# A change to a kernel

A Trainium2 kernel in raw Bass for eight cores. Each change is traced through the code before it is run; then its result is given, and at the end why.

## The reference

~~~python
import jax, jax.numpy as jnp
from jax import lax
import numpy as np
D_MODEL = 1024
BATCH = 8
SEQ = 2048
DEPTH = 2
DEC_BATCH = 128
DEC_SEQ = 1
PAST_LEN = 16384
PAGE_SIZE = 128
N_MIXERS = 2
N_POOL_LAYERS = (DEPTH + N_MIXERS - 1) // N_MIXERS
N_CONV_LAYERS = DEPTH // N_MIXERS
POOL_WINDOWS = (2, 4, 8, 16)
N_POOL_GROUPS = len(POOL_WINDOWS)
POOL_GROUP = D_MODEL // N_POOL_GROUPS
POOL_STATE = max(POOL_WINDOWS) - 1
CONV_WIDTH = 3
CONV_STATE = CONV_WIDTH - 1
D_CONV = D_MODEL
D_FF = 4 * D_MODEL
N_MEM = 256
MEM_HEADS = 4
MEM_HEAD_DIM = D_MODEL // MEM_HEADS
EPS = 1e-6
kernel_name = "hybrid_pool_shortconv_memxattn_step"
def rmsnorm(x, g):
    xf = x.astype(jnp.float32)
    y = xf * lax.rsqrt(jnp.mean(xf * xf, axis=-1, keepdims=True) + EPS)
    return (y * g.astype(jnp.float32)).astype(x.dtype)
def pool_mixer(u, prev, start_pos, w_pool, scale):
    b, t, d = u.shape
    ext = jnp.concatenate([prev, u], axis=1)
    c = jnp.cumsum(ext.astype(jnp.float32), axis=1)
    c = jnp.pad(c, ((0, 0), (1, 0), (0, 0)))
    end = c[:, POOL_STATE + 1:POOL_STATE + 1 + t]
    pos = start_pos + jnp.arange(t)
    means = []
    for g, w in enumerate(POOL_WINDOWS):
        sl = slice(g * POOL_GROUP, (g + 1) * POOL_GROUP)
        begin = c[:, POOL_STATE + 1 - w:POOL_STATE + 1 - w + t, sl]
        cnt = jnp.minimum(pos + 1, w).astype(jnp.float32)[None, :, None]
        means.append((end[..., sl] - begin) / cnt)
    pooled = jnp.concatenate(means, axis=-1) - u.astype(jnp.float32)
    pooled = pooled.reshape(b, t, N_POOL_GROUPS, POOL_GROUP).astype(u.dtype)
    y = jnp.einsum('btgc,gce->btge', pooled, w_pool).reshape(b, t, d)
    return y * scale, ext[:, -POOL_STATE:]
def conv_mixer(u, prev, w_in, w_conv, w_out):
    t = u.shape[1]
    bch = jnp.einsum('btd,de->bte', u, w_in)
    gate_b, gate_c, h = jnp.split(bch, 3, axis=-1)
    ext = jnp.concatenate([prev, gate_c * h], axis=1)
    conv = ext[:, 0:t] * w_conv[0]
    for k in range(1, CONV_WIDTH):
        conv = conv + ext[:, k:k + t] * w_conv[k]
    y = jnp.einsum('bte,ed->btd', gate_b * conv, w_out)
    return y, ext[:, -CONV_STATE:]
def mem_kv(mem, g_mem, w_kv):
    b, n, _ = mem.shape
    kv = jnp.einsum('bnd,de->bne', rmsnorm(mem, g_mem), w_kv)
    k, v = jnp.split(kv, 2, axis=-1)
    return (k.reshape(b, n, MEM_HEADS, MEM_HEAD_DIM), v.reshape(b, n, MEM_HEADS, MEM_HEAD_DIM))
def mem_attend(u, k, v, w_q, w_o):
    b, t, d = u.shape
    q = jnp.einsum('btd,de->bte', u, w_q).reshape(b, t, MEM_HEADS, MEM_HEAD_DIM)
    s = jnp.einsum('bthd,bnhd->bhtn', q, k).astype(jnp.float32) * (MEM_HEAD_DIM ** -0.5)
    p = jax.nn.softmax(s, axis=-1).astype(v.dtype)
    o = jnp.einsum('bhtn,bnhd->bthd', p, v).reshape(b, t, d)
    return jnp.einsum('btd,de->bte', o, w_o)
def sq_relu_mlp(u, w_up, w_down):
    h = jax.nn.relu(jnp.einsum('btd,df->btf', u, w_up))
    return jnp.einsum('btf,fd->btd', h * h, w_down)
def trunk(x, pool_prev, conv_prev, mem_k, mem_v, start_pos,
          g_mix, g_attn, g_ffn, g_final, w_pool, pool_scale,
          w_conv_in, w_conv, w_conv_out, w_q, w_o, w_up, w_down):
    new_pool, new_conv = [], []
    for i in range(DEPTH):
        j = i // N_MIXERS
        u = rmsnorm(x, g_mix[i])
        if i % N_MIXERS == 0:
            y, st = pool_mixer(u, pool_prev[j], start_pos, w_pool[j], pool_scale[j])
            new_pool.append(st)
        else:
            y, st = conv_mixer(u, conv_prev[j], w_conv_in[j], w_conv[j], w_conv_out[j])
            new_conv.append(st)
        x = x + y
        x = x + mem_attend(rmsnorm(x, g_attn[i]), mem_k[i], mem_v[i], w_q[i], w_o[i])
        x = x + sq_relu_mlp(rmsnorm(x, g_ffn[i]), w_up[i], w_down[i])
    return rmsnorm(x, g_final), jnp.stack(new_pool), jnp.stack(new_conv)
def setup_inputs(seed: int = 0) -> dict:
    key = jax.random.key(seed)
    ks = jax.random.split(key, 24)
    f32 = jnp.float32
    nrm = lambda k, shape, s: jax.random.normal(k, shape, f32) * s
    gain = lambda k, shape: 1.0 + 0.05 * jax.random.normal(k, shape, f32)
    mem_shape = (DEPTH, DEC_BATCH, N_MEM, MEM_HEADS, MEM_HEAD_DIM)
    return {
        "x_prompt": nrm(ks[0], (BATCH, SEQ, D_MODEL), 1.0),
        "x_sample": nrm(ks[1], (DEC_BATCH, DEC_SEQ, D_MODEL), 1.0),
        "state_pool": nrm(ks[2], (N_POOL_LAYERS, DEC_BATCH, POOL_STATE, D_MODEL), 1.0),
        "state_conv": nrm(ks[3], (N_CONV_LAYERS, DEC_BATCH, CONV_STATE, D_CONV), 1.0),
        "cache_mem_k": nrm(ks[4], mem_shape, 1.0),
        "cache_mem_v": nrm(ks[5], mem_shape, 1.0),
        "mem_prompt": nrm(ks[6], (BATCH, N_MEM, D_MODEL), 1.0),
        "g_mix": gain(ks[7], (DEPTH, D_MODEL)),
        "g_attn": gain(ks[8], (DEPTH, D_MODEL)),
        "g_mem": gain(ks[9], (DEPTH, D_MODEL)),
        "g_ffn": gain(ks[10], (DEPTH, D_MODEL)),
        "g_final": gain(ks[11], (D_MODEL,)),
        "w_pool": nrm(ks[12], (N_POOL_LAYERS, N_POOL_GROUPS, POOL_GROUP, POOL_GROUP), POOL_GROUP ** -0.5),
        "pool_scale": 0.5 + 0.1 * jax.random.normal(ks[13], (N_POOL_LAYERS, D_MODEL), f32),
        "w_conv_in": nrm(ks[14], (N_CONV_LAYERS, D_MODEL, 3 * D_CONV), D_MODEL ** -0.5),
        "w_conv": nrm(ks[15], (N_CONV_LAYERS, CONV_WIDTH, D_CONV), CONV_WIDTH ** -0.5),
        "w_conv_out": nrm(ks[16], (N_CONV_LAYERS, D_CONV, D_MODEL), D_CONV ** -0.5),
        "w_q": nrm(ks[17], (DEPTH, D_MODEL, D_MODEL), D_MODEL ** -0.5),
        "w_kv": nrm(ks[18], (DEPTH, D_MODEL, 2 * D_MODEL), D_MODEL ** -0.5),
        "w_o": nrm(ks[19], (DEPTH, D_MODEL, D_MODEL), D_MODEL ** -0.5),
        "w_up": nrm(ks[20], (DEPTH, D_MODEL, D_FF), D_MODEL ** -0.5),
        "w_down": nrm(ks[21], (DEPTH, D_FF, D_MODEL), D_FF ** -0.5),
    }
def reference(x_prompt, x_sample, state_pool, state_conv, cache_mem_k, cache_mem_v, mem_prompt,
              g_mix, g_attn, g_mem, g_ffn, g_final, w_pool, pool_scale,
              w_conv_in, w_conv, w_conv_out, w_q, w_kv, w_o, w_up, w_down):
    kvs = [mem_kv(mem_prompt, g_mem[i], w_kv[i]) for i in range(DEPTH)]
    mem_k_prompt = jnp.stack([kv[0] for kv in kvs])
    mem_v_prompt = jnp.stack([kv[1] for kv in kvs])
    b = x_prompt.shape[0]
    pool0 = jnp.zeros((N_POOL_LAYERS, b, POOL_STATE, D_MODEL), x_prompt.dtype)
    conv0 = jnp.zeros((N_CONV_LAYERS, b, CONV_STATE, D_CONV), x_prompt.dtype)
    y_prompt, new_pool_prompt, new_conv_prompt = trunk(
        x_prompt, pool0, conv0, mem_k_prompt, mem_v_prompt, 0,
        g_mix, g_attn, g_ffn, g_final, w_pool, pool_scale,
        w_conv_in, w_conv, w_conv_out, w_q, w_o, w_up, w_down)
    y_sample, new_pool_sample, new_conv_sample = trunk(
        x_sample, state_pool, state_conv, cache_mem_k, cache_mem_v, PAST_LEN,
        g_mix, g_attn, g_ffn, g_final, w_pool, pool_scale,
        w_conv_in, w_conv, w_conv_out, w_q, w_o, w_up, w_down)
    return (y_prompt, y_sample, new_pool_prompt, new_conv_prompt, mem_k_prompt, mem_v_prompt,
            new_pool_sample, new_conv_sample)
~~~

## The kernel

This version passes the check below. Parts that the changes do not touch are left out, as marked.

~~~python
import contextlib
from bisect import bisect_right
import numpy as np
import concourse.bass as bass
import concourse.mybir as mybir
from concourse.bass_utils import run_bass_kernel_spmd
F32 = mybir.dt.float32
BF16 = mybir.dt.bfloat16
AF = mybir.ActivationFunctionType
ALU = mybir.AluOpType
AX = mybir.AxisListType
PE, ACT, DVE, POOL, SP = "pe", "act", "dve", "pool", "sp"
# ... lines 13 to 22 left out
TILES = [(0, 416, 416, 0), (416, 416, 416, 0), (832, 416, 416, 0), (1248, 416, 416, 0), (1664, 400, 384, 16)]
NT = len(TILES)
TW = 416
# ... lines 26 to 28 left out
TAIL = 128
POOL_WINDOWS = (2, 4, 8, 16)
N_ATT_S = (7, 8)
class V:
    __slots__ = ("ap", "ivs", "excl")
    def __init__(self, ap, ivs, excl=False):
        self.ap, self.ivs, self.excl = ap, ivs, excl
# ... lines 36 to 45 left out
class Tracker:
# ... lines 47 to 56 left out
    def access(self, lo, hi, op, write, deps):
        i = self._split(lo)
        j = self._split(hi)
        for s in self.segs[i:j]:
            if s.w is not None and not (write and (s.rc or s.rd)):
# ... lines 62 to 71 left out
class Prog:
# ... lines 73 to 77 left out
    def add(self, eng, kind, fn, reads, writes, chan=None, after=()):
        op = Op()
        op.eng, op.kind, op.fn, op.chan = eng, kind, fn, chan
# ... lines 81 to 83 left out
        for v in reads:
            for lo, hi in v.ivs:
                self.tr.access(lo, hi, op, v.excl, deps)
        for v in writes:
            for lo, hi in v.ivs:
# ... lines 89 to 114 left out
def build_program():
# ... lines 116 to 152 left out
    PS = es.enter_context(nc.psum_tensor("PS", [128, 8, 512], F32))
    def DV(ap):
        return V(ap, [])
    class T:
        def __init__(self, off, dt, shape):
# ... lines 158 to 168 left out
            elif len(shape) == 3:
# ... lines 170 to 176 left out
        def __call__(self, *idx, p=None):
            idx = list(idx) + [slice(None)] * (len(self.shape) - len(idx))
            rng = []
            for i, d in zip(idx, self.shape):
                if isinstance(i, int):
                    rng.append((i, i + 1))
                else:
                    a = 0 if i.start is None else i.start
                    b = d if i.stop is None else i.stop
                    assert 0 <= a < b <= d, (idx, self.shape)
                    rng.append((a, b))
            key = (slice(None) if p is None else slice(p[0], p[1]),) + tuple(idx)
# ... lines 189 to 192 left out
            ivs = []
            def rec(dim, base):
                if dim == k - 1:
# ... lines 196 to 198 left out
                    ivs.append((self.off + lo * self.esz, self.off + hi * self.esz))
# ... lines 200 to 203 left out
            return V(ap, ivs)
    def sl(a, b):
        return slice(a, b)
    def PSv(bank, a, b, m=128):
        return V(PS[0:m, bank, a:b], [(PSB + bank * 2048, PSB + (bank + 1) * 2048)], excl=True)
    def PSr(bank, pat, m=128, **kw):
        return V(PS[0:m, bank, :].rearrange(pat, **kw), [(PSB + bank * 2048, PSB + (bank + 1) * 2048)], excl=True)
    def PSr2(bank):
        return V(PS[:, bank, 0:NCH * NS].rearrange("p (c b) -> p c b", c=NCH), PSv(bank, 0, 1).ivs, True)
    bank_ctr = [0]
    bank_mod = [7]
    def nxt():
        b = bank_ctr[0] % bank_mod[0]
        bank_ctr[0] += 1
        return b
    top = [0]
    def palloc(dt, shape):
        t = T(top[0], dt, shape)
# ... lines 222 to 225 left out
    U3 = [palloc(BF16, [NCH, TW]) for _ in range(NT)]
# ... lines 227 to 230 left out
    ONESB = palloc(BF16, [128])
# ... lines 232 to 236 left out
    OB = T(QS.off, BF16, [256])
# ... lines 238 to 243 left out
    class Scratch:
        def __init__(self, at=SCR0):
            self.top = at
        def alloc(self, dt, shape):
            t = T(self.top, dt, shape)
# ... lines 249 to 254 left out
    def mmx(out, lhsT, rhs, start, stop, is_transpose=False):
        P.add(PE, "c", lambda e, o=out.ap, l=lhsT.ap, r=rhs.ap: e.matmul(out=o, lhsT=l, rhs=r, start=start, stop=stop,
                                                                   is_transpose=is_transpose, skip_group_check=True),
              [lhsT, rhs], [out])
    def tp(out, in_, ident):
        P.add(PE, "c", lambda e, o=out.ap, i=in_.ap, d=ident.ap: e.transpose(out=o, in_=i, identity=d), [in_, ident], [out])
    def dot(out, in0, in1, acc):
        P.add(DVE, "c", lambda e, o=out.ap, a=in0.ap, b=in1.ap, c=acc.ap: e.scalar_tensor_tensor(
            out=o, in0=a, scalar=1.0, in1=b, op0=ALU.mult, op1=ALU.mult, accum_out=c), [in0, in1], [acc])
# ... lines 264 to 267 left out
    def act(out, in_, func, scale=1.0, bias=0.0):
        rd = [in_]
        sc = scale
        if isinstance(scale, V):
            rd.append(scale)
            sc = scale.ap
        P.add(ACT, "c", lambda e, o=out.ap, i=in_.ap: e.activation(out=o, in_=i, func=func, bias=bias, scale=sc), rd, [out])
    def stt(out, in0, scalar, in1, op0, op1, eng=DVE):
        rd = [in0, in1]
        sc = scalar
        if isinstance(scalar, V):
# ... lines 279 to 282 left out
    def tt(out, in0, in1, op, eng=DVE):
        P.add(eng, "c", lambda e, o=out.ap, a=in0.ap, b=in1.ap: e.tensor_tensor(out=o, in0=a, in1=b, op=op), [in0, in1], [out])
    def tsc(out, in0, s1, op0, eng=DVE):
        rd = [in0]
        sc = s1
        if isinstance(s1, V):
# ... lines 289 to 291 left out
    def cp(out, in_, eng=DVE):
        if eng == ACT:
            P.add(ACT, "c", lambda e, o=out.ap, i=in_.ap: e.copy(out=o, in_=i), [in_], [out])
        else:
            P.add(eng, "c", lambda e, o=out.ap, i=in_.ap: e.tensor_copy(out=o, in_=i), [in_], [out])
    def red(out, in_, eng=DVE):
        P.add(eng, "c", lambda e, o=out.ap, i=in_.ap: e.tensor_reduce(out=o, in_=i, axis=AX.X, op=ALU.add), [in_], [out])
    def memset(out, val, eng=DVE):
        P.add(eng, "c", lambda e, o=out.ap: e.memset(o, val), [], [out])
    def dma(q, out, in_, chan, after=()):
# ... lines 302 to 323 left out
    def claim(name, at=None):
        i = slot_free.pop(0) if at is None else at
        if at is not None:
# ... lines 327 to 332 left out
    USLOT = [T(U3OFF + i * NCH * D * 2, BF16, [NCH, D]) for i in range(2)]
# ... lines 334 to 336 left out
    def load(name, at=None):
# ... lines 338 to 340 left out
    def load_slowly(name):
        pieces.extend((name, kc) for kc in range(NCH))
# ... lines 343 to 351 left out
    memset(ONESB(), 1.0)
    memset(HALO(), 0.0)
    BUF = [T(SCRB + i * NCH * TW * 2, BF16, [NCH, TW]) for i in range(4)]
# ... lines 355 to 363 left out
    def norm_p(ti, U, RSTD, n=None):
        n = n or TILES[ti][1]
        bk = nxt()
        for i in range(2):
            for h in range(4):
                mmx(V(PS[32 * h:32 * h + 32, bk, 0:n], PSv(bk, 0, 1).ivs, True), ONESB(sl(0, 32)), U(4 * i + h, sl(0, n)), i == 0, i == 1)
        hi, lo = [T(RSTD.off + i * n * 2, BF16, [n]) for i in range(2)]
        cp(hi(), PSv(bk, 0, n), eng=ACT)
        tt(lo(), PSv(bk, 0, n), hi(), ALU.subtract)
    def norm_r(ti, U, RSTD, n=None):
        n = n or TILES[ti][1]
        bk = nxt()
        for i in range(2):
            mm(PSv(bk, 0, n), ONESB(), T(RSTD.off + i * n * 2, BF16, [n])(), i == 0, i == 1)
        act(PSv(bk, 0, n), PSv(bk, 0, n), AF.Ln, scale=1.0 / (32 * D), bias=EPS)
        act(RSTD(sl(0, n)), PSv(bk, 0, n), AF.Exp, scale=-0.5)
    def norm_s(ti, grow, U, RSTD, n=None, cs=range(NCH)):
        c0 = TILES[ti][0]
        n = n or TILES[ti][1]
        for c in cs:
            stt(U(c, sl(0, n)), X(c, sl(c0, c0 + n)), G(c, sl(grow, grow + 1)), RSTD(sl(0, n)), ALU.mult, ALU.mult)
# ... lines 385 to 387 left out
    def project(Wt, memn, dst, st, od, k, chan):
        bk = nxt()
# ... lines 390 to 393 left out
        cp(st(), PSv(bk, 0, 2 * NMEM), eng=ACT)
        cp(dst, V(st.ap.rearrange("p (j n) -> p j n", j=2), st().ivs), eng=DVE)
        dma(SP, DV(od[2 * k * 128:(2 * k + 2) * 128, :].rearrange("(j p) n -> p j n", p=128)),
            V(st.ap.rearrange("p (j n) -> p j n", j=2), st().ivs), chan)
    def prelude():
# ... lines 399 to 407 left out
        assert su.top <= U3OFF + U3_BYTES - TW * 4
        GV2 = T(ST[0].off, F32, [D])
        b1, b3 = Scratch(BUF[1].off), Scratch(BUF[3].off)
        XSR, UCB = b1.alloc(F32, [D]), b1.alloc(BF16, [D])
        UF = T(BUF[2].off, F32, [D])
        SCB = T(BUF[3].off, F32, [4, 256])
        STB = [b3.alloc(BF16, [D]) for _ in range(2)]
        UTM += [b3.alloc(BF16, [D]), T(BUF[2].off + UF.nbytes, BF16, [D])]
        PLS = b3.alloc(BF16, [NCH, NS])
        assert b3.top <= BUF[3].off + BUF[3].nbytes and b1.top <= BUF[1].off + BUF[1].nbytes
        STAT = T(SCRB + 4 * NCH * TW * 2, F32, [3, 20])
# ... lines 419 to 421 left out
        XB = XB[0:2] + [T(BUF[i].off, F32, [D]) for i in range(3)] + XB[2:4]
# ... lines 423 to 428 left out
        MEMN1 = T(GBC.off, BF16, [NCH, NMEM])
# ... lines 430 to 438 left out
        def rstd(i, p=None):
            act(st_(1, i, p), st_(0, i, p), AF.Ln, scale=1.0 / D, bias=EPS)
            act(st_(2, i, p), st_(1, i, p), AF.Exp, scale=-0.5)
        memset(STAT(), 1.0)
        act(st_(0, 19), st_(0, 18), AF.Exp)
# ... lines 444 to 456 left out
        cp(IDB(), IDF())
        def gains():
            bk = nxt()
            for c in range(NCH):
                tp(PSv(bk, c * 16, c * 16 + NGV), GV2(sl(c * 128, (c + 1) * 128), p=(0, NGV)), V(IDF.ap[0:NGV, 0:NGV], IDF().ivs))
            cp(G(sl(0, NCH), sl(0, NGV)), V(PS[:, bk, 0:128].rearrange("p (c r) -> p c r", c=NCH)[:, :, 0:NGV], PSv(bk, 0, 1).ivs, True))
        def poolw():
            for cc in range(2):
                for g in range(4):
                    stt(WP(cc, g), WPF[cc](g), G(2 * g + cc, sl(R_MIX, R_MIX + 1)), SCB(g), ALU.mult, ALU.mult)
        def weights():
            dma(POOL, SK(), DV(wsrc_sq(wsrc["wk0"])), f"w{slot_of['wk0']}", after=(P.last[ACT],))
        def poolws():
            for cc in range(2):
                tt(WPS(cc), WPF[cc](), SCB(), ALU.mult, eng=POOL)
# ... lines 472 to 474 left out
        def stA(tb):
# ... lines 476 to 478 left out
            tsc(u(), xrow(tb), st_(2, tb), ALU.mult)
        def last_rows():
            tb = 15
            pr = (96, 128)
            stt(UF(p=pr), XB[tb % NXB](p=pr), st_(2, tb, pr), GBC(p=pr), ALU.mult, ALU.mult)
            dma(SP, DV(npp_d), UF(p=(113, 128)), "uf")
        def stB(tb):
            bks = [nxt(), nxt()]
            utm, prev = UTM[tb % 4], UTM[(tb - 1) % 4]
            for c in range(NCH):
                wi = c // 2
                cs = sl(c * 128, (c + 1) * 128)
                bk, o = bks[c // 4], (c % 4) * 128
                b0 = wi * 160
                if tb == 0:
                    mmx(PSv(bk, o + 16, o + 128), utm(cs), BANDS(sl(b0 + 16, b0 + 128)), c % 4 == 0, True)
                    mmx(PSv(bk, o, o + 16), utm(cs), BANDS(sl(b0 + 144, b0 + 160)), False, True)
                else:
                    mmx(PSv(bk, o, o + 128), utm(cs), BANDS(sl(b0, b0 + 128)), c % 4 == 0, False)
                    mmx(PSv(bk, o, o + 16), prev(cs), BANDS(sl(b0 + 128, b0 + 144)), False, True)
            for half in range(2):
                cp(PLB[tb % 2](sl(half * 4, half * 4 + 4)), PSr(bks[half], "p (j t) -> p j t", j=4), eng=(ACT if half and tb % 2 else DVE))
        def stC(tb):
            bks = [nxt(), nxt()]
            pl = PLB[tb % 2]
            for half in range(2):
                for c in range(half * 4, half * 4 + 4):
                    mmx(PSv(bks[half], (c % 4) * 128, (c % 4 + 1) * 128), XB[tb % NXB](sl(c * 128, (c + 1) * 128)), IDF(),
                        c % 4 == 0, False, is_transpose=True)
                for g in range(half * 2, half * 2 + 2):
                    for j in range(2):
                        ec = 2 * g + j
                        out = PSv(bks[half], (ec % 4) * 128, (ec % 4 + 1) * 128)
                        for cc in range(2):
                            mmx(out, WP(cc, g, sl(j * 128, (j + 1) * 128)), pl(2 * g + cc), False, cc == 1)
                cp(X(sl(half * 4, half * 4 + 4), sl(tb * 128, (tb + 1) * 128)),
                   PSr(bks[half], "p (j t) -> p j t", j=4), eng=(ACT if half == 0 else DVE))
# ... lines 516 to 523 left out
        def mem_stats():
            for nb in range(2):
                sumsq(SQJ(), MR[nb](), st_(0, 16 + nb))
                rstd(16 + nb)
                tsc(MR[nb](), MR[nb](), st_(2, 16 + nb), ALU.mult)
        def mem_turn(half):
            bks = [nxt(), nxt()]
            for i in range(2):
                for j in range(2):
                    c = 4 * half + 2 * i + j
                    for nb in range(2):
                        tp(PSv(bks[i], j * 256 + nb * 128, j * 256 + (nb + 1) * 128), MR[nb](sl(c * 128, (c + 1) * 128)), IDF())
            for i in range(2):
                for j in range(2):
                    c = 4 * half + 2 * i + j
                    act(MEMN(c), PSv(bks[i], j * 256, (j + 1) * 256), AF.Copy, scale=G(c, sl(R_MEM, R_MEM + 1)))
                for j in range(2):
                    c = 4 * half + 2 * (1 - i) + j
                    tsc(MEMN1(c), PSv(bks[1 - i], j * 256, (j + 1) * 256), G(c, sl(R_MEM + 1, R_MEM + 2)), ALU.mult)
            if half == 1:
                spill.append(dma(SP, DV(memn_d), V(MEMN1.ap.rearrange("p c n -> p (c n)"), MEMN1().ivs), "spill"))
# ... lines 545 to 549 left out
        def wq_turn(dc):
            wt = WQT[dc % 2]
            for half in range(2):
                bk = nxt()
# ... lines 554 to 556 left out
                cp(wt(sl(half * 4, half * 4 + 4)), PSr(bk, "p (j t) -> p j t", j=4), eng=evac_eng())
        def foldk(dc):
            wt = WQT[dc % 2]
            for hp in range(2):
                bk = nxt()
# ... lines 562 to 565 left out
                cp(SQK(dc, sl(hp * 512, (hp + 1) * 512)), PSv(bk, 0, 512), eng=evac_eng())
        def foldv(h, nb):
            for half in range(2):
                bk = nxt()
# ... lines 570 to 572 left out
                cp(W("vwo0")(2 * h + nb, sl(half * 512, (half + 1) * 512)), PSv(bk, 0, 512), eng=evac_eng())
        P16 = (0, NS)
        def samples_a():
            bk = nxt()
            for c in range(NCH):
                tp(PSv(bk, c * 16, c * 16 + 16), XSR(sl(c * 128, (c + 1) * 128), p=P16), V(IDF.ap[0:NS, 0:NS], IDF().ivs))
            cp(X(sl(0, NCH), sl(SEQ, NTOK)), V(PS[:, bk, 0:128].rearrange("p (c r) -> p c r", c=NCH), PSv(bk, 0, 1).ivs, True))
            sumsq(UCB(p=P16), XSR(p=P16), st_(0, 18, P16))
            rstd(18, P16)
            stt(XSR(p=P16), XSR(p=P16), st_(2, 18, P16), GBC(p=P16), ALU.mult, ALU.mult)
            cp(UCB(p=P16), XSR(p=P16))
            dma(SP, DV(nps_d[:, 14, :]), XSR(p=P16), "ucf")
        def samples_b():
            bk = nxt()
# ... lines 587 to 593 left out
            cp(PLS(), V(PS[:, bk, 0:128].rearrange("p (c b) -> p c b", c=NCH), PSv(bk, 0, 1).ivs, True), eng=ACT)
        def samples_c():
            bk = nxt()
            for g in range(4):
                for j in range(2):
                    ec = 2 * g + j
                    for cc in range(2):
                        mm(PSv(bk, ec * 16, ec * 16 + 16), WPS(cc, g, sl(j * 128, (j + 1) * 128)), PLS(2 * g + cc), cc == 0, cc == 1)
            xv = X(sl(0, NCH), sl(SEQ, NTOK))
            tt(xv, V(PS[:, bk, 0:128].rearrange("p (c b) -> p c b", c=NCH), PSv(bk, 0, 1).ivs, True), xv, ALU.add)
# ... lines 604 to 641 left out
        late.extend(lambda k=k: kv("wv0", mv_d, k) for k in range(4))
        late.extend(lambda h=h, nb=nb: foldv(h, nb) for h in range(4) for nb in range(2))
    RSTDE = T(U3OFF + U3_BYTES - TW * 4, F32, [TW])
    RSTDQ = T(QS.off, F32, [TW])
# ... lines 646 to 648 left out
    def kv1_fill():
        TRK = T(BUF[1].off, BF16, [NCH, NMEM])
        TRV = [T(BUF[1].off + TRK.nbytes, BF16, [4, NMEM]), T(QS.off, BF16, [4, NMEM])]
# ... lines 652 to 654 left out
        def begin():
# ... lines 656 to 660 left out
            dma(SP, V(n.ap.rearrange("p c n -> p (c n)"), n().ivs), DV(memn_d), "memn", after=tuple(spill))
        def kv(name, od, dst, k):
            project(W(name), mem["n"], dst[k // 2](sl(k % 2 * 2, k % 2 * 2 + 2)), mem["st"][k % 2], od[1], k, f"kst{k % 2}")
        def foldk(dc):
            for hp in range(2):
                bk = nxt()
# ... lines 667 to 670 left out
                cp(W("wqk1")(dc, sl(hp * 512, (hp + 1) * 512)), PSv(bk, 0, 512), eng=evac_eng())
        def foldv(h, nb):
            for half in range(2):
                bk = nxt()
# ... lines 675 to 678 left out
                cp(W("vwo1")(2 * h + nb, sl(half * 512, (half + 1) * 512)), PSv(bk, 0, 512), eng=evac_eng())
# ... lines 680 to 685 left out
        trk = [T(TRK.off + hf * 4 * NMEM * 2, BF16, [4, NMEM]) for hf in range(2)]
# ... lines 687 to 694 left out
        def mid_k():
            free("kvx")
            claim("wqk1")
        items.append(mid_k)
# ... lines 699 to 714 left out
    def conv_begin():
        bank_mod[0] = 8
        s2 = Scratch(claim("convx").off)
        conv["gate"] = [s2.alloc(BF16, [NCH, TW]), BUF[2]]
        conv["ch"] = [s2.alloc(F32, [2 + TW]) for _ in range(2)]
# ... lines 720 to 724 left out
        conv["gc"] = [g.alloc(F32, [TW]) for _ in range(2)]
        conv["acc"] = [g.alloc(F32, [TW]) for _ in range(2)]
# ... lines 727 to 730 left out
    def conv_state2():
        STG, SCT = conv["stg"], conv["sct"]
        bk = nxt()
        for c in range(NCH):
            tp(PSv(bk, c * 32, (c + 1) * 32), STG(sl(c * 128, (c + 1) * 128), p=(0, 32)), V(IDF.ap[0:32, 0:32], IDF().ivs))
        cp(SCT(), V(PS[:, bk, 0:256].rearrange("p (c b j) -> p c b j", c=NCH, b=NS), PSv(bk, 0, 1).ivs, True))
    def conv_in(ti, mid):
        c0, n, npmt, ns = TILES[ti]
        last = ti == NT - 1
# ... lines 740 to 742 left out
        for c in range(NCH):
            k = c % 2
            bb, bc_, bh = nxt(), nxt(), nxt()
# ... lines 746 to 748 left out
            cp(GC[k](sl(0, n)), PSv(bc_, 0, n), eng=ACT)
            cp(CH[k](sl(0, 2)), HALO(c))
            tt(CH[k](sl(2, 2 + n)), PSv(bh, 0, n), GC[k](sl(0, n)), ALU.mult)
            act(ACC[k](sl(0, n)), CH[k](sl(2, 2 + n)), AF.Copy, scale=G(c, sl(R_WCONV + 2, R_WCONV + 3)))
            stt(ACC[k](sl(0, npmt)), CH[k](sl(1, 1 + npmt)), G(c, sl(R_WCONV + 1, R_WCONV + 2)), ACC[k](sl(0, npmt)),
                ALU.mult, ALU.add)
            stt(ACC[k](sl(0, npmt)), CH[k](sl(0, npmt)), G(c, sl(R_WCONV + 0, R_WCONV + 1)), ACC[k](sl(0, npmt)),
                ALU.mult, ALU.add)
            if last:
                for j in range(2):
                    stt(ACC[k](sl(npmt, n)), SCT(c, sl(0, NS), 1 - j), G(c, sl(R_WCONV + 1 - j, R_WCONV + 2 - j)),
                        ACC[k](sl(npmt, n)), ALU.mult, ALU.add)
                cp(conv["nc"](c), CH[k](sl(npmt, npmt + 2 + NS)))
            else:
                cp(HALO(c), CH[k](sl(npmt, npmt + 2)))
            tt(gate(c, sl(0, n)), PSv(bb, 0, n), ACC[k](sl(0, n)), ALU.mult)
            mid(c)
    def conv_out(ti):
        c0, n, npmt, ns = TILES[ti]
        Wco, gate = W("cout"), conv["gate"][ti % 2]
        for ec in range(NCH):
            bk = nxt()
            for kc in range(NCH):
                mm(PSv(bk, 0, n), Wco(kc, sl(ec * 128, (ec + 1) * 128)), gate(kc, sl(0, n)), kc == 0, kc == NCH - 1)
            tt(X(ec, sl(c0, c0 + n)), PSv(bk, 0, n), X(ec, sl(c0, c0 + n)), ALU.add)
    def conv_phase():
        conv_begin()
        for ti in range(NT):
            def mid(c, ti=ti):
                if c == 0 and ti:
                    conv_out(ti - 1)
                if ti == 0 and c == 2:
                    conv_state()
                if ti == 1 and c == 1:
                    conv_state2()
                if c == 1 and ti == NT - 1:
                    norm_a(SEQS[1][0], BUF[0], parts=2)
                if c == 2 and 0 < ti < NT - 1:
                    conv_nA(ti + 1)
                if c == (0 if ti == 0 else 2 if ti == NT - 1 else 3):
                    if ti == NT - 1:
                        norm_p(SEQS[1][0], BUF[0], RSTDQ)
                    else:
                        conv_nP(ti + 1)
                if c == (2 if ti == 0 else 3 if ti == NT - 1 else 5):
                    first_norm(1, RSTDQ) if ti == NT - 1 else conv_nB(ti + 1)
            conv_in(ti, mid)
        free("cin_b")
        load("wq1")
    def conv_tail():
        conv_out(NT - 1)
        free("cout")
        load_slowly("up1_0")
    def conv_tail2():
        STG, NCV = conv["stg"], conv["nc"]
        bks = [nxt(), nxt()]
        for c in range(NCH):
            tp(PSv(bks[c // 4], (c % 4) * 128, (c % 4 + 1) * 128, m=2 + NS), NCV(c), IDF())
        for hf in range(2):
            cp(STG(sl(hf * 512, (hf + 1) * 512), p=(0, 2 + NS)), PSv(bks[hf], 0, 512, m=2 + NS), eng=evac_eng())
        dma(SP, DV(ncp_d), STG(p=(0, 2)), "stg0")
        dma(SP, DV(ncs_d[:, 1, :]), STG(p=(2, 2 + NS)), "stg0")
        free("convx")
        load_slowly("dn1_0")
    def attn_phase(l, fill=()):
        bank_ctr[0] = bank_ctr[0] % 8 % 7
        bank_mod[0] = 7
        su = Scratch(U3OFF)
        KSU = [su.alloc(F32, [D]) for _ in range(4)]
# ... lines 818 to 823 stand in the diff
        qst = []
        QBU = [T(QS.off, BF16, [D]), T(U3OFF + 4 * 4096 + 2 * 4160 + 2 * TW * 4, BF16, [D])]
        assert QBU[1].off + QBU[1].nbytes <= RSTDE.off and su.top <= QBU[1].off
        QBA = [QBU[0], T(VWO.off + 2 * 4160, BF16, [D])]
        VSA = [T(VWO.off + i * 4160, BF16, [2, 4, 258]) for i in range(2)]
        WOS = T(WQK.off, BF16, [NCH, D])
        s2 = Scratch(SCRB)
        BT = [s2.alloc(BF16, [NCH, TW]) for _ in range(2)]
        PT = [s2.alloc(BF16, [NCH, TW]) for _ in range(2)]
        RSTDM = T(BT[0].off, F32, [TW])
        R = [T(BT[0].off + (i + 1) * TW * 4, F32, [TW]) for i in range(3)]
        H = [PT[1], PT[0]]
        HS = s2.alloc(BF16, [NCH, NS])
        seq = SEQS[l]
        n_last = TILES[NT - 1][1]
        n_att = N_ATT_S[l]
        OBK = 7
        def stage(b):
            return (KSU, VSU, "u") if b < n_att else (KSA, VSA, "a")
        def N2a(k):
            norm_a(seq[k], BT[k % 2])
        def N2p(k):
            norm_p(seq[k], BT[k % 2], RSTD)
        def N2b(k):
            norm_b(seq[k], R_ATTN + l, BT[k % 2], RSTD)
        def QSAMP():
            Wq = W(f"wq{l}")
            npmt = TILES[NT - 1][2]
            for hf in range(2):
                bk = nxt()
                for kc in range(NCH):
                    mm(PSv(bk, 0, 512, m=NS), BT[1](kc, sl(npmt, npmt + NS)), Wq(kc, sl(hf * 512, (hf + 1) * 512)), kc == 0, kc == NCH - 1)
                cp(QS(sl(hf * 512, (hf + 1) * 512), p=(0, NS)), PSv(bk, 0, 512, m=NS), eng=ACT)
            qst.append(dma(SP, DV(q_d[l]), QS(p=(0, NS)), "qst"))
# ... lines 858 to 864 stand in the diff
                bd = nxt()
                for x in range(2):
                    mm(PSv(bd, 0, n), ONESB(), pt(2 * h + x, sl(0, n)), x == 0, x == 1)
                act(PSv(bd, 0, n), PSv(bd, 0, n), AF.Ln)
# ... lines 869 to 883 stand in the diff
            for ec in range(NCH):
                bk = nxt()
                for m in range(NCH):
                    mm(PSv(bk, 0, n), VWO(m, sl(ec * 128, (ec + 1) * 128)), pt(m, sl(0, n)), m == 0, m == NCH - 1)
                tt(X(ec, sl(c0, c0 + n)), PSv(bk, 0, n), X(ec, sl(c0, c0 + n)), ALU.add)
                mid(ec)
        def SDK(b):
            KS, _, nm = stage(b)
            for x in range(2):
                i = (2 * b + x) % 4
                dma(SP, KS[i](), DV(ck_d[l, b, x * 128:(x + 1) * 128, :]), f"k{nm}{i}")
        def SDQ(b):
            dma(SP, (QBU if b < n_att else QBA)[b % 2](), DV(q_d[l, b:b + 1, :].broadcast_to([128, D])), f"qb{b % 2}", after=tuple(qst))
        def SDV(b):
            _, VS, nm = stage(b)
            v = VS[b % 2]
            for x in range(2):
                memset(v(x, sl(0, 4), sl(256, 257)), 1.0, eng=POOL)
                dma(POOL, v(x, sl(0, 4), sl(0, 256)), DV(cv_d[l, b, x * 128:(x + 1) * 128, :].rearrange("p (h e) -> p h e", h=4)), f"v{nm}{b % 2}")
        def SA(b):
            KS, _, _ = stage(b)
            qb = (QBU if b < n_att else QBA)[b % 2]
            for x in range(2):
                for h in range(4):
                    kv = KS[(2 * b + x) % 4](sl(h * 256, (h + 1) * 256))
                    dot(kv, kv, qb(sl(h * 256, (h + 1) * 256)), SS(b % 4, sl(x * 4 + h, x * 4 + h + 1)))
            memset(PBZ[b % 2](), 0.0, eng=POOL)
        def SE(b):
            act(PBZ[b % 2](sl(0, 8), b), SS(b % 4), AF.Exp, scale=1.0 / 16.0)
        def SB(b):
            _, VS, _ = stage(b)
            for x in range(2):
                for h in range(4):
                    mmx(V(PS[32 * h:32 * h + NS, OBK, 0:257], PSv(OBK, 0, 1).ivs, True), PBZ[b % 2](x * 4 + h),
                        VS[b % 2](x, h, sl(0, 257)), b == 0 and x == 0, b == NS - 1 and x == 1)
        def sample(b):
            last = n_att - 1 if b < n_att else NS - 1
            if b not in (0, n_att):
                SB(b - 1)
            if b < last:
                SDK(b + 1)
                SDV(b + 1)
                SDQ(b + 1)
            SA(b)
        def fin_a():
            for h in range(4):
                p = (32 * h, 32 * h + NS)
                pv = lambda a, b_: V(PS[p[0]:p[1], OBK, a:b_], PSv(OBK, 0, 1).ivs, True)
                recip(RDS(p=p), pv(256, 257))
                tsc(OB(p=p), pv(0, 256), RDS(p=p), ALU.mult)
        def fin_b():
            for h in range(4):
                p = (32 * h, 32 * h + NS)
                bk = nxt()
                for j in range(2):
                    mm(PSv(bk, j * NS, (j + 1) * NS), OB(sl(j * 128, (j + 1) * 128), p=p),
                       V(IDB.ap[p[0]:p[1], p[0]:p[1]], IDB().ivs), True, True)
                cp(OTS(sl(2 * h, 2 * h + 2)), V(PS[:, bk, 0:2 * NS].rearrange("p (j b) -> p j b", j=2), PSv(bk, 0, 1).ivs, True),
                   eng=evac_eng())
        XSM = X(sl(0, NCH), sl(SEQ, NTOK))
        def small(Wt, rhs):
            bk = nxt()
            for ec in range(NCH):
                for kc in range(NCH):
                    mm(PSv(bk, ec * NS, (ec + 1) * NS), Wt(kc, sl(ec * 128, (ec + 1) * 128)), rhs(kc), kc == 0, kc == NCH - 1)
            return bk
        def fin_c():
            tt(XSM, PSr2(small(WOS, OTS)), XSM, ALU.add)
            act(HS(), XSM, AF.Square)
        U4 = U3[NT - 1]
        npm = TILES[NT - 1][2]
        def fin_n():
            bk = nxt()
            for c in range(NCH):
                mm(PSv(bk, 0, NS), ONESB(), HS(c), c == 0, c == NCH - 1)
            act(PSv(bk, 0, NS), PSv(bk, 0, NS), AF.Ln, scale=1.0 / D, bias=EPS)
            act(RSTDM(sl(0, NS)), PSv(bk, 0, NS), AF.Exp, scale=-0.5)
            for c in range(NCH):
                stt(U4(c, sl(npm, npm + NS)), X(c, sl(SEQ, NTOK)), G(c, sl(R_FFN + l, R_FFN + l + 1)), RSTDM(sl(0, NS)), ALU.mult, ALU.mult)
        def mini_a():
            bk = small(W(f"up{l}_0"), lambda kc: U4(kc, sl(npm, npm + NS)))
            r = R[0](sl(0, NCH * NS))
            act(r, PSv(bk, 0, NCH * NS), AF.Relu)
            tt(HS(), V(R[0].ap[:, 0:NCH * NS].rearrange("p (c b) -> p c b", c=NCH), r.ivs),
               V(R[0].ap[:, 0:NCH * NS].rearrange("p (c b) -> p c b", c=NCH), r.ivs), ALU.mult)
        def mini_b():
            tt(XSM, PSr2(small(W(f"dn{l}_0"), HS)), XSM, ALU.add)
        rc = [0]
        def N3a(ti):
            norm_a(ti, BT[1] if ti == 0 else U3[ti], TILES[ti][2])
        def N3p(ti):
            norm_p(ti, BT[1] if ti == 0 else U3[ti], RSTDM if ti > 1 else RSTD, TILES[ti][2])
        def N3b(ti):
            norm_b(ti, R_FFN + l, BT[1] if ti == 0 else U3[ti], RSTDM if ti > 1 else RSTD, TILES[ti][2])
        def stA(q, ti, j, mid=None):
            c0, n, npmt, ns = TILES[ti]
            n = npmt if q == 0 else n
            Wu = W(f"up{l}_{q}")
            h = H[j % 2]
            u = BT[1] if q == 0 and ti == 0 else U3[ti]
            for fc in range(NCH):
                bk = nxt()
                for kc in range(NCH):
                    mm(PSv(bk, 0, n), Wu(kc, sl(fc * 128, (fc + 1) * 128)), u(kc, sl(0, n)), kc == 0, kc == NCH - 1)
                r = R[rc[0] % 3]
                rc[0] += 1
                act(r(sl(0, n)), PSv(bk, 0, n), AF.Relu)
                if q == 0:
                    act(h(fc, sl(0, n)), r(sl(0, n)), AF.Square)
                else:
                    tt(h(fc, sl(0, n)), r(sl(0, n)), r(sl(0, n)), ALU.mult)
                if mid is not None:
                    mid(fc)
        def stB(q, ti, j, mid=None, cols=None):
            c0, n, npmt, ns = TILES[ti]
            n = npmt if q == 0 else n
            a0, a1 = cols or (0, n)
            Wd = W(f"dn{l}_{q}")
            h = H[j % 2]
            for ec in range(NCH):
                bk = nxt()
                for fc in range(NCH):
                    mm(PSv(bk, 0, a1 - a0), Wd(fc, sl(ec * 128, (ec + 1) * 128)), h(fc, sl(a0, a1)), fc == 0, fc == NCH - 1)
                tt(X(ec, sl(c0 + a0, c0 + a1)), PSv(bk, 0, a1 - a0), X(ec, sl(c0 + a0, c0 + a1)), ALU.add)
                if summed[0] is not None:
                    summed[0](ec)
                if mid is not None:
                    mid(ec)
        if l == 1:
            SDK(0)
            SDV(0)
        def pre_of(b, first):
            return (lambda: SE(b - 1)) if b > first else None
        todo = [(pre_of(b, 0), lambda b=b: sample(b)) for b in range(n_att)]
        todo.append((pre_of(n_att, 0), lambda: SB(n_att - 1)))
        def step():
            if todo:
                todo.pop(0)[1]()
# ... lines 1022 to 1027 stand in the diff
                    trickle()
                if l == 0 and (k == 1 or k == 0 and m > 3):
                    late.pop(0)()
                if k == 0:
                    if l == 1 and m == 1:
                        conv_tail()
                    if m == 1:
                        N2a(1)
                    if m == 3:
                        N2p(1)
                    if m == 5:
                        N2b(1)
                    if l == 1 and m == 6:
                        conv_tail2()
                    return
                if k == 1 and m == 0:
                    N2p(2)
                if k == 1 and m == 2:
                    N2b(2)
                if l == 0 and k == 1:
                    return
                if m == 3:
                    pre()
                if m == 5:
# ... lines 1052 to 1062 stand in the diff
                SDK(0)
                SDV(0)
            if k + 2 < NT:
                N2a(k + 2)
# ... lines 1067 to 1075 stand in the diff
                        pre()
                    if ec == 3:
                        step()
                    if k < NT - 1:
                        if ec == 4:
                            N2p(k + 2) if k + 2 < NT else N3p(0)
                        if ec == 7:
                            N2b(k + 2) if k + 2 < NT else N3b(0)
                O(k - 1, mid_k)
        SDK(n_att)
        def mid_o(ec):
            if ec == 0:
                N3a(1)
            if ec % 2 == 0:
                trickle()
            if ec == 1:
                pre()
            if ec == 3:
                step()
            if ec == 4:
                N3p(1)
            if ec == 6:
                N3b(1)
        O(NT - 1, mid_o)
        assert not todo and not pieces
        SDV(n_att)
        SDQ(n_att)
        yield
        todo = [(pre_of(b, n_att), lambda b=b: sample(b)) for b in range(n_att, NS)]
        def last_k():
            SB(NS - 1)
            free(f"vwo{l}")
            load(f"dn{l}_1")
            dma(POOL, WOS(), DV(wsrc_sq(wo_d[l])), "wos")
            if l == 0:
                dma(SP, DV(nps_d[:, 0:14, :]), DV(spool_d.rearrange("(b j) d -> b j d", j=15)[:, 1:15, :]), "d2d")
        def settle():
            mini_b()
            free(f"wqk{l}", f"up{l}_0", f"dn{l}_0")
            load(f"up{l}_2")
        todo.append((pre_of(NS, n_att), last_k))
        todo += [(None, f) for f in (fin_a, fin_b, fin_c, fin_n, mini_a, settle)]
        items = [(q, ti) for q in range(4) for ti in range(NT)]
        def mid_m(c):
            if c == 1:
                pre()
            if c == 3:
                step()
            if (c in (1, 4, 6) or pace or l == 1 and c == 3 and len(fill) > 2) and not todo and fill:
                f = fill[0]
                if not (hasattr(f, "need") and not slot_free):
                    fill.pop(0)
                    if f is not None:
                        f()
        stA(0, 0, 0, mid_m)
        cp(U3[0](), BT[1]())
        for j, (q, ti) in enumerate(items):
            if q == 0 and ti + 2 < NT:
                N3a(ti + 2)
            if j + 1 < len(items):
                q1, t1 = items[j + 1]
                stA(q1, t1, j + 1, mid_m)
                if t1 == NT - 1 and q1:
                    free(f"up{l}_{q1}")
                    if q1 < 3:
                        load(f"dn{l}_{q1 + 1}")
            nrm = q == 0 and ti + 2 < NT
# ... lines 1143 to 1145 left out
            if l == 1 and j == len(items) - 1:
                stB(q, ti, j, mid_m, (TAIL, n_last))
                yield ("T", j)
# ... lines 1149 to 1151 left out
            if ti == NT - 1 and q:
# ... lines 1153 to 1157 left out
    def finish_phase():
        OUT, RST = [], []
        for i in range(2):
            o = claim(f"final{i}").off
            OUT.append(T(o, F32, [NCH, TW]))
            RST.append(T(o + OUT[i].nbytes, F32, [TW]))
# ... lines 1164 to 1172 left out
        def block(a, b, SQ):
# ... lines 1174 to 1176 left out
            RS = RST[k]
            out = OUT[k] if n == TW else T(OUT[k].off, F32, [NCH, n])
# ... lines 1179 to 1181 left out
            def scale(cs):
                for c in cs:
                    stt(out(c), X(c, sl(a, b)), G(c, sl(R_FINAL, R_FINAL + 1)), RS(sl(0, n)), ALU.mult, ALU.mult)
# ... lines 1185 to 1188 left out
            return sq, lambda: norm_p(0, SQ, RS, n), lambda: norm_r(0, SQ, RS, n), scale, RS
        def tile(ti):
            sq, p, r, scale, _ = block(TILES[ti][0], TILES[ti][0] + TILES[ti][1], U3[ti])
            return sq, [p, None, r] + [lambda c=c: scale((c, c + 1)) for c in range(0, NCH, 2)]
        def rest():
            t0, n = TILES[NT - 1][0], TILES[NT - 1][1]
            sq, p, r, scale, _ = block(t0 + TAIL, t0 + n, T(U3[NT - 1].off, BF16, [NCH, n - TAIL]))
            return sq, [p, None, None, r], lambda: scale(range(NCH))
        def last():
            t0 = TILES[NT - 1][0]
            SQ = T(U3[NT - 1].off + NCH * (TILES[NT - 1][1] - TAIL) * 2, BF16, [NCH, TAIL])
            sq, _, _, scale, RS = block(t0, t0 + TAIL, SQ)
            def stat():
                bk = nxt()
                for c in range(NCH):
                    mm(PSv(bk, 0, TAIL), ONESB(), SQ(c), c == 0, c == NCH - 1)
                act(PSv(bk, 0, TAIL), PSv(bk, 0, TAIL), AF.Ln, scale=1.0 / D, bias=EPS)
                act(RS(sl(0, TAIL)), PSv(bk, 0, TAIL), AF.Exp, scale=-0.5)
            return sq, stat, lambda: scale(range(NCH))
        return tile, rest, last
    prelude()
    for at in attn_phase(0, kv1_fill()):
# ... lines 1211 to 1224 left out
    for at in attn_phase(1, fill):
        if at == (2, NT - 1):
            f_tile, f_rest, f_last = finish_phase()
        elif at and at[0] == "A" and at[1] >= 3 * NT:
            if at[1] < 4 * NT - 1:
                summed[0], its = f_tile(at[1] - 3 * NT)
# ... lines 1231 to 1233 left out
        elif at and at[0] == "T":
            fill.extend(its)
            summed[0], l_stat, l_scale = f_last()
        elif at and at[0] == 3 and at[1] < NT - 1:
            fill.extend(its)
# ... lines 1239 to 1250 left out
    def emit(name, e):
        known = {}
        for op in P.q[name]:
# ... lines 1254 to 1266 left out
            elif op.sig:
# ... lines 1268 to 1354 left out
~~~

## The check

Each version is built for the chip and then run in the instruction-level simulator with its race detector on. The run must end, and the outputs must be finite and agree with the reference within bounds. A version can fail by a data race, a semaphore race, a deadlock, NaN or inf, wrong values, a read of memory that it has not written, or a refusal by the build. The simulator fills memory that was never written with NaN and refuses most reads of bytes that still belong to an earlier tile. The race detector takes semaphore waits and drains, with what follows from them, as order. Queue order serves between TensorE's matmuls and transposes, except in the row-tile case below; on another engine it does not order a compute instruction's write after an earlier compute instruction's read, whatever the distance. It also counts as data races, when nothing orders them, two engines on one PSUM bank and 32-partition quadrant, reads included; two matmuls from different row tiles of one tiling mode into one bank and quadrant; and two Pool instructions in which different Q7 cores both read or both write the same 16 partitions, the cores being counted from each operand's start partition. A wait on an engine's compute instruction covers its earlier compute instructions. Most reads of SBUF or PSUM bytes last written under another tensor's name are refused, padding included.

## Change 1, to the kernel above

~~~diff
--- before.py
+++ after.py
@@ -818,6 +818,7 @@
         VSU = [su.alloc(BF16, [2, 4, 258]) for _ in range(2)]
         RD = [su.alloc(F32, [TW]) for _ in range(2)]
         RSTD = T(RSTDE.off, F32, [TW])
+        RDP = [T(RD[1].off + i * TW * 2, BF16, [TW]) for i in range(2)]
         assert su.top <= RSTD.off
         WQK, VWO = W(f"wqk{l}"), W(f"vwo{l}")
         KSA = [T(WQK.off + i * 4096, F32, [D]) for i in range(4)]
@@ -858,7 +859,7 @@
             SDQ(0)
             free(f"wq{l}")
             load_slowly(f"up{l}_1" if l else "up0_0")
-        def S(k, mid):
+        def S(k, mid, before):
             n = TILES[seq[k]][2]
             ut, pt = BT[k % 2], PT[k % 2]
             def den(h):
@@ -869,15 +870,41 @@
                 act(RD[h % 2](sl(0, n)), PSv(bd, 0, n), AF.Exp, scale=-1.0)
                 for x in range(2):
                     tt(pt(2 * h + x, sl(0, n)), pt(2 * h + x, sl(0, n)), RD[h % 2](sl(0, n)), ALU.mult)
+            def den_sums():
+                bd = nxt()
+                for x in range(2):
+                    for h in range(4):
+                        mmx(V(PS[32 * h:32 * h + 32, bd, 0:n], PSv(bd, 0, 1).ivs, True), ONESB(sl(0, 32)), pt(2 * h + x, sl(0, n)), x == 0, x == 1)
+                act(PSv(bd, 0, n), PSv(bd, 0, n), AF.Ln, scale=32.0)
+                act(PSv(bd, 0, n), PSv(bd, 0, n), AF.Exp, scale=-1.0)
+                cp(RDP[0](sl(0, n)), PSv(bd, 0, n), eng=ACT)
+                tt(RDP[1](sl(0, n)), PSv(bd, 0, n), RDP[0](sl(0, n)), ALU.subtract)
+            spread = []
+            def den_spread():
+                bks = [nxt() for _ in range(4)]
+                for i in range(2):
+                    for h in range(4):
+                        p = (32 * h, 32 * h + 32)
+                        mmx(PSv(bks[h], 0, n), V(ONESB.ap[p[0]:p[1]], ONESB().ivs), RDP[i](sl(0, n), p=p), i == 0, i == 1)
+                spread.extend(bks)
+            def den_mul(h):
+                for x in range(2):
+                    tt(pt(2 * h + x, sl(0, n)), PSv(spread[h], 0, n), pt(2 * h + x, sl(0, n)), ALU.mult)
+            whole = k == NT - 1
             for m in range(NCH):
                 bk = nxt()
                 for kc in range(NCH):
                     mm(PSv(bk, 0, n), WQK(kc, sl(m * 128, (m + 1) * 128)), ut(kc, sl(0, n)), kc == 0, kc == NCH - 1)
                 act(pt(m, sl(0, n)), PSv(bk, 0, n), AF.Exp, scale=1.0 / 16.0)
-                if m % 2 == 1 and m > 1:
+                if whole and m % 2 == 1 and m > 1:
                     den(m // 2 - 1)
+                if before is not None:
+                    if m == 0:
+                        before[1]()
+                    if m < 4:
+                        before[2](m)
                 mid(m)
-            return lambda: den(3)
+            return (lambda: den(3), None, None) if whole else (den_sums, den_spread, den_mul)
         def O(k, mid):
             c0, _, n, _ = TILES[seq[k]]
             pt = PT[k % 2]
@@ -1022,6 +1049,7 @@
         def pre():
             if todo and todo[0][0] is not None:
                 todo[0][0]()
+        dens = None
         for k in range(NT):
             def mid_s(m, k=k):
                 if m % 2 and k:
@@ -1052,11 +1080,11 @@
                     step()
             if k == 1:
                 QSAMP()
-                den3()
+                dens[0]()
                 if l == 0:
                     free("wv0")
                     load_slowly("dn0_0")
-            den3 = S(k, mid_s)
+            dens = S(k, mid_s, dens)
             if l == 0 and k == 1:
                 free("wo0")
                 load_slowly("up0_1")
@@ -1067,9 +1095,9 @@
             elif k + 2 == NT:
                 N3a(0)
             if k > 0:
-                def mid_k(ec, k=k, den3=den3):
-                    if ec == 0:
-                        den3()
+                def mid_k(ec, k=k, dens=dens):
+                    if ec == (0 if k == NT - 1 else 5):
+                        dens[0]()
                     if ec % 2 == 0:
                         trickle()
                     if ec == 1:
~~~

### Trace

1. Hunks in order.
- Hunk 1: `RDP`, two BF16 [TW] views over the bytes of `RD[1]`.
- Hunk 2: `S` gains the argument `before`.
- Hunk 3: adds `den_sums` (one bank, then `RDP`), `den_spread` (four banks kept in `spread`) and `den_mul(h)` (reads `spread[h]`). Per-head `den` stays only for k = 4. The new loop calls `before[1]()` at m = 0 and `before[2](m)` at m = 0..3.
- Hunks 4 and 5: `dens` starts as None. At k = 1 `dens[0]()` runs, and each `S` gets the previous `dens`.
- Hunk 6: `mid_k` calls `dens[0]()` at ec 5, or at ec 0 when k = 4.

2. Space and aliasing of `RDP`. Two views of 416*2 = 832 bytes fill 1664 bytes, exactly `RD[1]` at 416*4. Nothing leaves the old allocation. `den(1)` at k = 4, m = 5 writes `RD[1]`, after `den_spread` for tile 3 was issued at m = 0. Both are byte intervals in the tracker, so the write waits for the matmul reads. `norm_p` places bf16 halves over an F32 row in the same way.

3. Which tile is handled when.
- k = 0: `S(0, mid_s, None)`, no `before`.
- k = 1: `dens[0]()` makes sums for tile 0; `S(1)` spreads and multiplies `PT[0]`; `O(0)` follows. At ec 5 `mid_k` holds the dens of tile 1, so `den_sums` reads `PT[1]`.
- k = 2: `S(2)` overwrites `PT[0]`, last needed by the finished `O(0)`, and multiplies `PT[1]`; then `O(1)`.
- k = 4: `before` belongs to tile 3. The dens of tile 4 are `(den(3), None, None)`, and only element 0 is called, at ec 0. `O(4)` then follows `O(3)`.

Every tile is normalised before its own `O`, provided the banks hold what they should.

4. Arithmetic of the new route. `den_sums` puts head h on partitions 32h..32h+31, each with the full sum. Ln with scale 32 and Exp with scale -1 give 1/(32*sum). The spread adds 32 equal rows of the high half and of the low half, giving 1/sum. `RDP[0]` is written before the subtract reads it.

5. Legality. The sums use 128 rows and four column quadrants in one bank. Per the Trainium skill's PSUM page, groups in different quadrants of a bank are independent, so the four start flags do not disturb each other. The spread uses row tiles 0, 32, 64 and 96, with lhsT and rhs both at partition 32h, and each row tile has its own bank, which avoids the row-tile collision. Each DVE `tt` has one PSUM input. Nothing is refused here.

6. Do the four spread banks survive until their reads? `nxt` rotates blindly: `b = bank_ctr[0] % bank_mod[0]`, with `bank_mod[0] = 7` set on entering `attn_phase`. Nothing reserves a bank. Call the spread banks indices 0, 1, 2, 3. They are read at m = 0, 1, 2, 3, after that m's own `nxt()`. The next draws are 4, 5, 6, then 7 = bank 0, 8 = bank 1, 9 = bank 2, 10 = bank 3. So index 9 must not be drawn before `den_mul(2)`, nor index 10 before `den_mul(3)`.

7. Layer 1, k = 1. mid(0) has `N2p(2)`: 4. m = 1 draws 5. mid(1) only trickles. m = 2 draws 6, before `den_mul(2)`. mid(2) has `N2b(2)`, apparently one bank through `norm_r`: 7. m = 3 draws 8, before `den_mul(3)`. Index 10 is not reached, so this trip holds.

8. Layers' k = 2..4 have no `late` and no `N2p(2)`. m = 1, 2, 3 draw 4, 5, 6. At k = 4, `den(0)` at m = 3 draws one more, index 7 = bank 0, already read. `pre()` comes in mid(3), after `den_mul(3)`. In layer 1 of the printed lines no extra draw appears there. These trips hold.

9. Layer 0, k = 1. Here `if l == 0 and (k == 1 or k == 0 and m > 3): late.pop(0)()` runs at every m. Pops: 4 at k = 0 (m = 4..7) and 8 at k = 1, making 12. The last entries put in `late` are 4 `kv("wv0", ...)` and 8 `foldv(h, nb)`. Could k = 1 pop something smaller instead? Lines 604 to 641 are left out, but `O(0)` needs all of `vwo0`, `free("wv0")` stands before `S(1)`, and `free("wo0")` right after it. The eight pops of k = 1 are therefore the eight `foldv` calls. Each has `for half in range(2): bk = nxt()`, two banks.

10. The count for that trip:
- m = 0: own bank, then the spread takes 0, 1, 2, 3; `den_mul(0)` reads bank 0. mid(0): `foldv` draws 4, 5; `N2p(2)` draws 6.
- m = 1: own bank is index 7 = bank 0. `den_mul(1)` reads bank 1, still good. mid(1): `foldv` draws 8 = bank 1 and 9 = bank 2. Bank 2 holds head 2's reciprocals, not yet read.
- m = 2: own bank is index 10 = bank 3, filled with raw scores over head 3's reciprocals. `den_mul(2)` then reads bank 2, which holds a half of `foldv`'s product over 512 columns.
- mid(2): `foldv` draws 11, 12 = banks 4, 5, and `N2b(2)` bank 6. m = 3 draws bank 0. `den_mul(3)` reads bank 3: the scores of m = 2.

11. Is this a race or wrong values? `PSv` registers the whole bank as an exclusive interval, and `P.add` takes accesses in program order. The overwriting matmul follows the spread group in TensorE's queue order, and `den_mul(2)` waits for the `foldv` matmuls and follows its evacuation. Accesses are ordered, only on the wrong contents. A matmul with start set also overwrites rather than adds, so bank 2 is purely foreign data.

12. n = 416 columns, all within the 512 columns written by `foldv`, and the spread has already written those n columns of bank 3; no unwritten byte is read. Heads 2 and 3 of the first sequence tile in layer 0 are scaled by weight products and by scores instead of 1/sum. Those factors are finite and may be negative. `O(0)` adds the result into X, and later norms take squares of it, so growth stays bounded and no overflow is visible. Half of the heads of one tile are wrong by far more than rounding.

13. Weighing. Arithmetic, aliasing, tiling and tile handover all close. The bank rotation does not: in layer 0 at k = 1 the spread banks of heads 2 and 3 are redrawn before `den_mul` reads them. The draws follow from program order, hence it happens on every schedule, with no race and no NaN. The forecast is finite but wrong outputs.

Verdict before the run: it gives wrong values (chance of passing: 4 in 100).

### Result

The version gave wrong values.

~~~text
output 0 (8, 2048, 1024): relative error 6.350e-01 (under 2e-2 is asked for); farthest at (2, 13, 666): 3.795445203781128 for -3.493171453475952
output 1 (128, 1, 1024): relative error 4.493e-03 (under 2e-2 is asked for); farthest at (16, 0, 746): 0.1054583266377449 for 0.08407951891422272
output 2 (1, 8, 15, 1024): relative error 2.274e-07 (under 2e-2 is asked for); farthest at (0, 5, 11, 816): 3.8622078895568848 for 3.8622117042541504
output 3 (1, 8, 2, 1024): relative error 5.373e-03 (under 2e-2 is asked for); farthest at (0, 7, 1, 715): -4.854157447814941 for -4.896419048309326
output 4 (2, 8, 256, 4, 256): relative error 2.350e-03 (under 2e-2 is asked for); farthest at (0, 1, 206, 1, 77): -1.5013550519943237 for -1.5135269165039062
output 5 (2, 8, 256, 4, 256): relative error 2.347e-03 (under 2e-2 is asked for); farthest at (0, 3, 172, 3, 131): -0.31371262669563293 for -0.3261323571205139
output 6 (1, 128, 15, 1024): relative error 5.627e-08 (under 2e-2 is asked for); farthest at (0, 12, 14, 515): 3.7244129180908203 for 3.7244110107421875
output 7 (1, 128, 2, 1024): relative error 3.834e-03 (under 2e-2 is asked for); farthest at (0, 80, 1, 537): -6.729045391082764 for -6.681748390197754
~~~

## Trying a fix

Step 10 found it: in layer 0 at k = 1, `foldv` and the m = 2 scores redraw the `spread` banks of heads 2 and 3 before `den_mul` reads them. That fits output 0's 6.350e-01; every other output is within 2e-2. The reads must precede any further `nxt()`.

~~~diff
--- before.py
+++ after.py
@@ -902,6 +902,6 @@
                     if m == 0:
                         before[1]()
-                    if m < 4:
-                        before[2](m)
+                        for h in range(4):
+                            before[2](h)
                 mid(m)
             return (lambda: den(3), None, None) if whole else (den_sums, den_spread, den_mul)
~~~

All four `den_mul` calls now follow `den_spread` at m = 0, before `mid(0)`. With the score bank, five consecutive banks of seven are drawn, and no draw falls between a spread and its reads. `RDP`, the tile handover and the row tiles stay as they were, and a tracker that orders accesses by bank sees the same kinds of access. What remains is a precision or ordering fault hidden by the wrong factors; the other outputs make that unlikely. Chance of passing: 93 in 100.

The patched version passed the check.

The run confirms that issuing the four `den_mul` calls at m = 0 cures the fault; the patched version was not run on a chip. It gives up the spacing over m = 0..3, also on trips that steps 7 and 8 found sound. "The reads must precede any further `nxt()`" is too strict: each need only precede the draw that returns its bank. Naming `foldv` rests on step 9's inference past left-out lines.

## Why change 1 failed

The rotation in `nxt` decides the case: a bank keeps its contents only until the counter, modulo `bank_mod[0]`, returns to it. Before the change, `den` drew one bank and moved the reciprocals into `RD` with no draw between, so no callback could disturb them. The reuse is in program order and the tracker orders the accesses, so a chip would compute the same wrong factors (not run).

The trace in hindsight. The forecast was right. Steps 6 and 10 decided it: the limits on indices 9 and 10, then the count that draws 8 and 9 in mid(1) and 10 at m = 2. Recounted, both agree with the code.

Step 7 guessed that `N2b(2)` takes one bank, since `norm_b` is left out; neither overwrite in step 10 depends on it. Step 9 inferred the contents of `late` past left-out lines; four `kv` and eight `foldv` entries make the 12 pops.

The patched version settles the doubts about `RDP`, the row tiles and the handover of `dens` as far as the check reaches, since it keeps them all. It no longer has the staggered reads of steps 7 and 8, so its pass does not test those counts.

To carry over. When a change holds PSUM banks from a rotating counter across later callbacks, count every draw between the write and the last read, separately for each layer and trip with extra work hooked in. A dependency tracker orders the reuse but does not keep the old contents.
